# A change to a kernel

A Trainium2 kernel in Tile for eight cores. Each change is traced through the code before it is run; then its result is given, and at the end why.

## The inputs

From the reference program:

~~~python
D_MODEL = 2048
BATCH = 1
SEQ = 256
DEPTH = 2
N_A_LAYERS = DEPTH // 2
N_B_LAYERS = DEPTH - N_A_LAYERS
CONV_WIDTH = 31
N_HEADS = 16
HEAD_DIM = D_MODEL // N_HEADS
D_FF = -(-(8 * D_MODEL) // (3 * 256)) * 256
BRANCHES = ((128, 1), (512, 4), (2048, 16))
BLOCK = 128
RMS_EPS = 1e-6
LN_EPS = 1e-5
kernel_name = "yoco_conformer_dilated_alibi"
_drawn_inputs = setup_float32
def setup_float32(seed: int = 0) -> dict:
    key = jax.random.key(0)
    ks = jax.random.split(key, 24)
    D, F, W = D_MODEL, D_FF, CONV_WIDTH
    def dense(k, shape, fan_in):
        return jax.random.normal(k, shape, jnp.float32) * (fan_in ** -0.5)
    def gain(k, shape):
        return 1.0 + 0.02 * jax.random.normal(k, shape, jnp.float32)
    def bias(k, shape):
        return 0.02 * jax.random.normal(k, shape, jnp.float32)
    return {
        "x": jax.random.normal(ks[0], (BATCH, SEQ, D), jnp.float32),
        "a_norm_g": gain(ks[1], (N_A_LAYERS, D)),
        "conv_w1": dense(ks[2], (N_A_LAYERS, D, 2 * D), D),
        "conv_b1": bias(ks[3], (N_A_LAYERS, 2 * D)),
        "conv_dw": dense(ks[4], (N_A_LAYERS, W, D), W),
        "conv_dw_b": bias(ks[5], (N_A_LAYERS, D)),
        "conv_ln_g": gain(ks[6], (N_A_LAYERS, D)),
        "conv_ln_b": bias(ks[7], (N_A_LAYERS, D)),
        "conv_w2": dense(ks[8], (N_A_LAYERS, D, D), D),
        "conv_b2": bias(ks[9], (N_A_LAYERS, D)),
        "kv_norm_g": gain(ks[10], (D,)),
        "w_k": dense(ks[11], (D, D), D),
        "w_v": dense(ks[12], (D, D), D),
        "b_norm_g": gain(ks[13], (N_B_LAYERS, D)),
        "w_q": dense(ks[14], (N_B_LAYERS, D, D), D),
        "w_o": dense(ks[15], (N_B_LAYERS, D, D), D),
        "ffn_norm_g": gain(ks[16], (DEPTH, D)),
        "ffn_w_gate": dense(ks[17], (DEPTH, D, F), D),
        "ffn_w_up": dense(ks[18], (DEPTH, D, F), D),
        "ffn_w_down": dense(ks[19], (DEPTH, F, D), F),
        "final_norm_g": gain(ks[20], (D,)),
    }
def setup_float32(seed=0):
    import zlib
    import numpy as np
    out = dict(_drawn_inputs(seed))
    spreads = {}
    factors = {'a_norm_g': 3.868,
     'conv_b1': 3.753,
     'conv_ln_g': 3.528,
     'conv_ln_b': 4.124,
     'kv_norm_g': 7.289,
     'b_norm_g': 8.0,
     'ffn_norm_g': 3.105,
     'final_norm_g': 2.864}
    for name, (base, spread) in spreads.items():
        noise = np.random.default_rng([zlib.crc32(name.encode()), seed]).standard_normal(out[name].shape)
        drawn = base * np.exp(spread * noise) if base else spread * noise
        out[name] = __import__('jax').numpy.asarray(drawn.astype(out[name].dtype))
    for name, factor in factors.items():
        out[name] = (out[name] * factor).astype(out[name].dtype)
    return out
def setup_inputs():
    return {k: jnp.asarray(v).astype(jnp.bfloat16) for k, v in setup_float32(0).items()}
~~~

## The kernel

This version passes the check below. Parts that the changes do not touch are left out, as marked.

~~~python
import numpy as np
from concourse import mybir
import concourse.bass as bass
BF = mybir.dt.bfloat16
F16 = mybir.dt.float16
F32 = mybir.dt.float32
A = mybir.ActivationFunctionType
OP = mybir.AluOpType
AX = mybir.AxisListType
ET = mybir.EngineType
NC = 8
D = 2048
FF = 704
W = 31
WP = 25
P = 128
CORES = ("core_a", "core_b", "hbm")
def input_shard_spec():
    last3 = (None, None, CORES)
    return {
        "conv_dw": last3,
        "conv_dw_b": (None, CORES),
# ... lines 23 to 32 left out
        "ffn_w_up": last3,
        "ffn_w_down": (None, CORES, None),
    }
def _bias_table():
    q = np.arange(128, 256)[:, None]
    k = np.arange(256)[None, :]
    d = q - k
    mult = ((d <= 128).astype(np.float64) + (d % 4 == 0) + (d % 16 == 0)) * (d >= 0)
    lnm = np.log(np.maximum(mult, 1.0))
    out = np.zeros((8, 128, 2, 256), np.float32)
    for h in range(16):
        slope = 2.0 ** (-8.0 * (h + 1) / 16)
        out[h // 2, :, h % 2, :] = np.where(mult > 0, lnm - slope * d, -1e30)
    return out.reshape(8 * 128, 512)
def kernel(tc, ins, outs):
    nc = tc.nc
    V, S, T, G, SY = nc.vector, nc.scalar, nc.tensor, nc.gpsimd, nc.sync
# ... lines 50 to 65 left out
    with tc.sbuf_pool(name="sb", bufs=1) as pool, tc.psum_pool(name="ps", bufs=8) as pp:
        def sb(shape, dt, name, tag=None, bufs=None):
            kw = {}
            if tag:
                kw["tag"] = tag
            if bufs:
                kw["bufs"] = bufs
            return pool.tile(shape, dt, name=name, **kw)
        def bank(dt=F32):
            return pp.tile([P, 512] if dt == F32 else [P, 1024], dt, name="bank", tag="bank")
        def per_t(shape, dt, name):
            return [sb(shape, dt, f"{name}{t}") for t in range(2)]
# ... lines 78 to 91 left out
        with tc.collective(replica_groups=[list(range(8))], shared_outs=shared, sems=32) as cc, \
                tc.manual_schedule(engines={ET.PE, ET.DVE, ET.Activation, ET.Pool, ET.SP}):
            sem_i = [0]
            def send(dst, src, **pat):
                s = cc.sems[sem_i[0]]
                sem_i[0] += 1
                inc = cc.remote_dma_broadcast_einops(dst, src, remote_sem=s, **pat)
                cc.wait_inc(s, inc, acquire=[dst])
            wq_hist = []
            hold = [None]
            def after(ins_, other, why):
                tc.add_manual_dep(ins_, other.name,
                                  mybir.DependencyInfo(mybir.DependencyClass.Sync, mybir.DependencyReason.DATA),
                                  reason=why)
            deep = [3]
            rec = {}
            def wload(out, in_):
                depth = deep[0]
                ins_ = SY.dma_start(out=out, in_=in_).ins
                if hold[0] is not None:
                    after(ins_, hold[0], "leave the rings to the exchanges")
                    hold[0] = None
                if len(wq_hist) >= depth:
                    after(ins_, wq_hist[-depth], "keep the DMA rings shallow")
                wq_hist.append(ins_)
            warm = sb([P, 1], F32, "warm")
            V.memset(warm[:], 0.0)
            def table(func):
                S.activation(out=warm[:], in_=warm[:], func=func)
            x_sb = [sb([P, D], BF, f"x{t}", tag=f"xs{t}") for t in range(2)]
            k16 = sb([P, 496], F16, "k16")
            VR = [sb([P, P], BF, f"VR{i}") for i in range(5)]
            rows = {}
            pos = [0, 0, 0, 0, 0]
            def vload(eng, name, ap, n, which=0):
                rows[name] = (which, pos[which])
                eng.dma_start(out=VR[which][pos[which]:pos[which] + n, :], in_=ap)
                pos[which] += n
            ident16 = k16[:, 0:128]
            S.dma_start(out=ident16, in_=c16_d[:, 0:128])
            k32 = sb([P, P], F32, "k32")
            dwb = sb([1, 256], BF, "dwb")
            pidg = G.partition_id()
            vload(G, "b1a", ins["conv_b1"][:, bass.ds(pidg * 256, 256)].rearrange("o (c p) -> (o c) p", p=P), 2, 2)
            vload(G, "b1g", ins["conv_b1"][:, bass.ds(pidg * 256 + D, 256)].rearrange("o (c p) -> (o c) p", p=P), 2, 2)
            G.dma_start(out=dwb[:], in_=ins["conv_dw_b"][:, :])
            vload(G, "lng", ins["conv_ln_g"].rearrange("o (c p) -> (o c) p", p=P), 2, 4)
            vload(G, "lnb", ins["conv_ln_b"].rearrange("o (c p) -> (o c) p", p=P), 2, 4)
            vload(G, "b2", ins["conv_b2"].rearrange("o (c p) -> (o c) p", p=P), 2, 4)
            vload(G, "fg", ins["ffn_norm_g"].rearrange("o (c p) -> (o c) p", p=P), 4, 4)
            def late_loads():
                vload(G, "bg", ins["b_norm_g"].rearrange("o (k p) -> (o k) p", p=P), 16, 3)
                vload(G, "kvg", ins["kv_norm_g"].rearrange("(k p) -> k p", p=P), 16, 3)
            w1v = ins["conv_w1"][0].rearrange("(k p) f -> p k f", p=P)
            w1 = []
            def load_x(t):
                for hf in range(2):
                    (S if (t, hf) == (0, 1) else SY).dma_start(out=x_sb[t][:, 1024 * hf:1024 * hf + 1024],
                                 in_=ins["x"][0, t * P:(t + 1) * P, 1024 * hf:1024 * hf + 1024])
            load_x(0)
            vload(S, "ag", ins["a_norm_g"].rearrange("o (k p) -> (o k) p", p=P), 16)
            vload(S, "dw", ins["conv_dw"].rearrange("o i (c p) -> (o i c) p", p=P), 2 * W, 1)
            table(A.Silu)
            for c in range(4):
                w = sb([P, 4, 512], BF, f"w1_{c}", tag=f"wq{c}")
                for d, n in ((0, 4),) if c < 3 else ((0, 2), (2, 2)):
                    for g in (1, 0):
                        SY.dma_start(out=w[:, d:d + n, 256 * g:256 * g + 256],
                                     in_=w1v[:, 4 * c + d:4 * c + d + n, bass.ds(pid * 256 + D * g, 256)])
                w1.append(w)
            load_x(1)
            w2 = []
            w2v = ins["conv_w2"][0].rearrange("(k p) f -> p k f", p=P)
            for c in range(2):
                w = sb([P, 8, 256], BF, f"w2_{c}", tag=f"wq{4 + c}")
                for d in range(2):
                    wload(w[:, 4 * d:4 * d + 4, :], w2v[:, 8 * c + 4 * d:8 * c + 4 * d + 4, :])
                w2.append(w)
            def load_gu(l, g, depth, part=None):
                gv = ins["ffn_w_gate"][l].rearrange("(k p) f -> p k f", p=P)
                uv = ins["ffn_w_up"][l].rearrange("(k p) f -> p k f", p=P)
                c0, n, kk = ((0, 256, 4), (256, 448, 2))[g]
                deep[0] = depth
                halves = [sb([P, 8, 2 * n], BF, f"gu{l}_{g}{c}", tag=f"gu{g}{c}") for c in range(2)]
                todo = [(c, d, h) for c in range(2) for d in range(0, 8, kk) for h in range(2)]
                def some(m):
                    for c, d, h in todo[:m]:
                        ks = slice(8 * c + d, 8 * c + d + kk)
                        wload(halves[c][:, d:d + kk, h * n:(h + 1) * n], (gv, uv)[h][:, ks, c0:c0 + n])
                    del todo[:m]
                if part is None:
                    some(len(todo))
                    return halves
                some(part)
                return halves, some
            gu0a, more0 = load_gu(0, 0, 4, 5)
            gu = [gu0a, None]
            dn_more = []
            def load_dn(l):
                w = sb([P, 6, D], BF, f"dn{l}", tag="dn")
                todo = [(hf, k) for hf in range(2) for k in range(6)]
                def some(m):
                    for hf, k in todo[:m]:
                        r_ = k * P if k < 5 else FF - P
                        wload(w[:, k, 1024 * hf:1024 * hf + 1024],
                              ins["ffn_w_down"][l, r_:r_ + P, 1024 * hf:1024 * hf + 1024])
                    del todo[:m]
                some(12 if l == 0 else 11)
                if l == 1:
                    dn_more.append(some)
                return w
            mhalf = sb([P, 1], F32, "mhalf")
            V.memset(mhalf[:], -0.5)
            eps6 = sb([P, 1], F32, "eps6")
            V.memset(eps6[:], 1e-6)
            oneb = sb([P, P], BF, "oneb")
            V.memset(oneb[:], 1.0)
            invd = sb([P, 1], BF, "invd")
            V.memset(invd[:], 1.0 / D)
            ucv = sb([P, 2, 30 + 256], F16, "ucv")
            V.memset(ucv[:, :, 0:30], 0.0)
            def small(name, n=1):
                return sb([P, n], F32, name, tag=f"sm_{name}", bufs=2)
            def work(name, dt=F32, n=256, bufs=2):
                return sb([P, n], dt, name, tag=f"wk_{name}", bufs=bufs)
            def rsqrt(dst, src):
                n = src.shape[0]
                G.tensor_tensor(out=dst, in0=src, in1=mhalf[0:n, :], op=OP.pow)
            identb = sb([P, P], BF, "identb")
            V.tensor_copy(identb[:], ident16)
            VT = [None] * 5
            def vtrans(i):
                n = pos[i]
                vb = bank(BF)
                T.transpose(vb[:, 0:n], VR[i][0:n, :], identb[0:n, 0:n])
                VT[i] = sb([P, n], F32, f"VT{i}")
                V.tensor_copy(VT[i][:], vb[:, 0:n])
            def vec(name, i=0, n=1):
                w_, r_ = rows[name]
                return VT[w_][:, r_ + i:r_ + i + n]
            xo = sb([P, 2, 256], BF, "xo")
            diag = sb([P, 2, W, P], BF, "diag", tag="dn")
            xgT = sb([P, 16, 256], F16, "xgT", tag="xgT")
            ssx = [sb([P, 2], F32, f"ssx{t}") for t in range(2)]
            rBx = [None, None]
            dgx = [None, None]
            cps = [None, None]
            ps1 = [None, None]
            def x_trans_pe(t, k0, k1):
                tb = bank(BF)
                for k in range(k1 - k0):
                    T.transpose(tb[:, k * P:(k + 1) * P], x_sb[t][:, (k0 + k) * P:(k0 + k + 1) * P], identb[:])
                return tb
            def x_trans(t, k0, k1, eng):
                x_trans_ev(t, k0, k1, eng, x_trans_pe(t, k0, k1))
            def x_trans_ev(t, k0, k1, eng, tb):
                n = k1 - k0
                if eng is V:
                    V.tensor_tensor(out=xgT[:, k0:k1, t * P:(t + 1) * P],
                                    in0=tb[:, 0:n * P].rearrange("p (k n) -> p k n", k=n),
                                    in1=vec("ag", k0, n).unsqueeze(2).to_broadcast([P, n, P]), op=OP.mult)
                else:
                    for k in range(n):
                        S.activation(out=xgT[:, k0 + k, t * P:(t + 1) * P], in_=tb[:, k * P:(k + 1) * P],
                                     func=A.Copy, scale=vec("ag", k0 + k))
            def warm_up(n):
                wz = bank()
                for i in range(n):
                    T.matmul(wz[:, 0:P], lhsT=oneb[:], rhs=oneb[:], start=True, stop=True)
            def x_sq(t):
                for hf in range(2):
                    S.activation(out=r7[t][:, 1024 * hf:1024 * hf + 1024].bitcast(BF), in_=x_sb[t][:, 1024 * hf:1024 * hf + 1024],
                                 func=A.Square, scale=float(D) ** -0.5, accum_out=ssx[t][:, hf:hf + 1])
            def x_ms(t):
                ms = small("ms")
                V.tensor_scalar(out=ms[:], in0=ssx[t][:, 0:1], scalar1=ssx[t][:, 1:2], scalar2=1e-6, op0=OP.add, op1=OP.add)
                dgx[t] = small("rs")
                rsqrt(dgx[t][:], ms[:])
            def x_dg(t):
                dg = work("dg", F16, P)
                V.tensor_scalar(out=dg[:], in0=ident16, scalar1=dgx[t][:], scalar2=None, op0=OP.mult)
                dgx[t] = dg
            def x_own(t):
                G.tensor_copy(xo[:, t, :], x_sb[t][:, bass.ds(pidg * 256, 256)])
            def x_rB(t):
                ps = bank()
                T.matmul(ps[:, 0:P], lhsT=oneb[:], rhs=dgx[t][:], start=True, stop=True)
                rB = sb([P, P], F32, "rB", tag="rB", bufs=2)
                S.activation(out=rB[:], in_=ps[:, 0:P], func=A.Copy)
                rBx[t] = rB
            def taps(eng, lst):
                for c, i in lst:
                    if eng is S:
                        S.activation(out=diag[:, c, i, :], in_=identb[:], func=A.Copy, scale=vec("dw", 2 * i + c))
                    else:
                        eng.tensor_scalar(out=diag[:, c, i, :], in0=identb[:], scalar1=vec("dw", 2 * i + c), scalar2=None, op0=OP.mult)
            def w1_mm(t, cs, half=None):
                if ps1[t] is None:
                    ps1[t] = bank()
                for ch in cs:
                    order = [(kt, m) for kt in range(4 * ch, 4 * ch + 4) for m in (2, 3, 0, 1)]
                    if half is not None:
                        order = order[8 * half:8 * half + 8]
                    elif ch == 3:
                        order[8:] = [(kt, m) for m in (2, 3, 0, 1) for kt in (14, 15)]
                    for kt, m in order:
                            T.matmul(ps1[t][:, m * P:(m + 1) * P], lhsT=w1[ch][:, kt % 4, m * P:(m + 1) * P],
                                     rhs=xgT[:, kt, t * P:(t + 1) * P], start=(kt == 0 and m == 2), stop=(kt == 15),
                                     skip_group_check=True)
            def glu(t):
# ... lines 302 to 318 left out
            def conv_mm(t, cs=(0, 1)):
                if cs[0] == 0:
                    cps[t] = bank()
                    T.matmul(cps[t][:, 0:256], lhsT=oneb[0:1, :], rhs=dwb[:], start=True, stop=False, skip_group_check=True)
                pc = cps[t]
                n = W if t == 0 else WP
                for c in cs:
                    for i in range(n):
                        T.matmul(pc[:, c * P:(c + 1) * P], lhsT=ucv[:, c, t * P + i:t * P + i + P], rhs=diag[:, c, i, :],
                                 start=False, stop=(i == W - 1), skip_group_check=True)
            cv = {}
            def conv_dve(t, taps_):
# ... lines 331 to 335 left out
                for i in taps_:
                    for c in range(2):
                        src = ucv[:, c, t * P + i:t * P + i + P]
                        acc = cv["acc"][c]
                        if i == WP:
                            V.tensor_scalar(out=acc, in0=src, scalar1=vec("dw", 2 * i + c), scalar2=None, op0=OP.mult)
                        else:
                            V.scalar_tensor_tensor(out=cv["fin"][:, c * P:(c + 1) * P] if i == W - 1 else acc, in0=src,
                                                   scalar=vec("dw", 2 * i + c), in1=acc, op0=OP.mult, op1=OP.add)
            def conv_join(t):
                for c in range(2):
                    T.matmul(cps[t][:, c * P:(c + 1) * P], lhsT=cv["fin"][:, c * P:(c + 1) * P], rhs=ident16,
                             start=False, stop=True, skip_group_check=True)
            def conv_stats(t):
                pc = cps[t]
                bs = sb([P, 6], F32, "bs", tag="bs", bufs=2)
                V.bn_stats(out=bs[:], in_=pc[:, 0:256])
                mv = small("mv", 2)
                V.bn_aggr(out=mv[:], in_=bs[:])
                mvi = V.scalar_tensor_tensor(out=mv[:, 1:2], in0=mv[:, 0:1], scalar=mv[:, 0:1], in1=mv[:, 1:2], op0=OP.mult, op1=OP.add)
                rec['mv', t] = mvi.ins
                send(r0[t][:], mv[:], repeat="R p f -> S p R f")
# ... lines 358 to 374 left out
            def ln_mm(t):
                zc, dl = lnp[t]
                tb = bank()
                for c in range(2):
                    T.matmul(tb[:, c * P:(c + 1) * P], lhsT=zc[:, c * P:(c + 1) * P], rhs=dl[:], start=True, stop=True)
                lnp[t] = tb
            def ln_b(t):
                tb = lnp[t]
                zs = work("zs", F16)
                for c in range(2):
                    rec['zs', t] = S.activation(out=zs[:, c * P:(c + 1) * P], in_=tb[:, c * P:(c + 1) * P], func=A.Silu,
                                 scale=vec("lng", c), bias=vec("lnb", c)).ins
                    if t == 0:
                        send(r1[t][:, :, c * P:(c + 1) * P], zs[:, c * P:(c + 1) * P], repeat="R p f -> S p R f")
                if t == 1:
                    send(r1[t][:], zs[:], repeat="R p f -> S p R f")
            hh = [[None, None] for _ in range(4)]
            def square(h32):
                sq = work("sq", BF)
                S.activation(out=sq[:], in_=h32, func=A.Square)
                return sq
            def stats(sq, dst):
                pst = bank()
                for c in range(2):
                    T.matmul(pst[:, 0:1], lhsT=sq[:, c * P:(c + 1) * P], rhs=invd[:], start=(c == 0), stop=(c == 1))
                sp = small("sp")
                V.tensor_scalar(out=sp[:], in0=pst[:, 0:1], scalar1=1e-6 / NC, scalar2=None, op0=OP.add)
                send(dst[:], sp[:], repeat="R p f -> S p R f")
# ... lines 403 to 419 left out
                pay = work("pay", F16)
                for c in range(2):
                    V.tensor_scalar(out=h1[:, c * P:(c + 1) * P], in0=ps[:, c * P:(c + 1) * P], scalar1=vec("b2", c),
                                    scalar2=None, op0=OP.add)
                for c in range(2):
                    rec['p2', t] = V.tensor_scalar(out=pay[:, c * P:(c + 1) * P], in0=h1[:, c * P:(c + 1) * P], scalar1=vec("fg", c),
                                    scalar2=None, op0=OP.mult).ins
                send(r2[t][:], pay[:], repeat="R p f -> S p R f")
                hh[1][t] = h1
                return square(h1[:])
            def rstd_a(s_):
                s = small("st")
                V.tensor_reduce(out=s[:], in_=s_[:].rearrange("p r o -> p o r"), axis=AX.X, op=OP.add)
                rs = small("rs")
                rsqrt(rs[:], s[:])
                return rs
            def rstd_b(rs):
                dg = work("dg", F16, P)
                V.tensor_scalar(out=dg[:], in0=ident16, scalar1=rs[:], scalar2=None, op0=OP.mult)
                return dg
            def rstd_bcast(dg):
                ps = bank()
                T.matmul(ps[:, 0:P], lhsT=oneb[:], rhs=dg[:], start=True, stop=True)
                rB = sb([P, P], F32, "rB", tag="rB", bufs=2)
                S.activation(out=rB[:], in_=ps[:, 0:P], func=A.Copy)
                return rB
            def act_rhs(r, kt):
                return r[:, kt // 2, (kt % 2) * P:(kt % 2 + 1) * P]
            act = [None, None]
            last_mm = [None]
            GU = {"g0": (0, (0, 128)), "u0": (0, (256, 384)), "gx": (1, (256, 384)), "ux": (1, (640, 768)),
                  "g1": (1, (0, 128)), "u1": (1, (512,))}
            def gu_mm(r, wt, name, regs=(0, 1), ps=None):
                tl_, cols = GU[name]
                ps = ps or bank()
                for reg, col in enumerate(cols):
                    if reg not in regs:
                        continue
                    for kt in range(16):
                        T.matmul(ps[:, reg * P:(reg + 1) * P], lhsT=wt[tl_][kt // 8][:, kt % 8, col:col + P],
                                 rhs=act_rhs(r, kt), start=(kt == 0), stop=(kt == 15))
                return ps
            pair = [None, None]
            def gu_pair(r, wt, kts):
                if kts[0] == 0:
                    pair[:] = [bank(), bank()]
                for kt in kts:
                    for b_, name in enumerate(("gx", "ux")):
                        tl_, cols = GU[name]
                        for reg, col in enumerate(cols):
                            T.matmul(pair[b_][:, reg * P:(reg + 1) * P], lhsT=wt[tl_][kt // 8][:, kt % 8, col:col + P],
                                     rhs=act_rhs(r, kt), start=(kt == 0 and reg == 0), stop=(kt == 15), skip_group_check=True)
            gst = {}
            def both(rB):
                return rB[:].unsqueeze(1).to_broadcast([P, 2, P])
            def halves2(ap):
                return ap.rearrange("p (a n) -> p a n", a=2)
            def gu_ev(t, ps, name, rB):
                at = act[t]
                if name in ("g0", "g1", "gx"):
                    g = work("g")
                    s = work("s")
                    gst[t, name] = s
                    V.tensor_tensor(out=halves2(g[:]), in0=halves2(ps[:, 0:256]), in1=both(rB), op=OP.mult)
                    S.activation(out=s[:], in_=g[:], func=A.Tanh, scale=0.5)
                    if name == "gx":
                        w = work("w")
                        gst[t, "w"] = w
                        V.tensor_tensor(out=w[0:64, 0:P], in0=ps[64:128, P:2 * P], in1=rB[64:128, :], op=OP.mult)
                        V.scalar_tensor_tensor(out=s[64:128, P:2 * P], in0=s[0:64, P:2 * P], scalar=1.0, in1=g[0:64, P:2 * P],
                                               op0=OP.add, op1=OP.mult)
                        V.scalar_tensor_tensor(out=s[:, 0:P], in0=s[:, 0:P], scalar=1.0, in1=g[:, 0:P],
                                               op0=OP.add, op1=OP.mult)
                    else:
                        V.scalar_tensor_tensor(out=s[:], in0=s[:], scalar=1.0, in1=g[:], op0=OP.add, op1=OP.mult)
                elif name == "u0":
                    u = work("u")
                    V.tensor_tensor(out=halves2(u[:]), in0=halves2(ps[:, 0:256]), in1=both(rB), op=OP.mult)
                    V.scalar_tensor_tensor(out=at[:, 0:2 * P], in0=gst[t, "g0"][:], scalar=0.5, in1=u[:],
                                           op0=OP.mult, op1=OP.mult)
                elif name == "ux":
                    u = work("u")
                    w = gst[t, "w"]
                    s = gst[t, "gx"]
                    V.tensor_tensor(out=u[0:64, 0:P], in0=ps[64:128, 0:P], in1=rB[64:128, :], op=OP.mult)
                    V.tensor_tensor(out=u[64:128, 0:P], in0=ps[0:64, P:2 * P], in1=rB[0:64, :], op=OP.mult)
                    V.tensor_tensor(out=u[64:128, P:2 * P], in0=ps[64:128, P:2 * P], in1=rB[64:128, :], op=OP.mult)
                    V.tensor_tensor(out=w[64:128, P:2 * P], in0=ps[0:64, 0:P], in1=rB[0:64, :], op=OP.mult)
                    V.scalar_tensor_tensor(out=at[:, 4 * P:5 * P], in0=s[:, 0:P], scalar=0.5, in1=u[:, 0:P],
                                           op0=OP.mult, op1=OP.mult)
                    V.scalar_tensor_tensor(out=at[64:128, 5 * P:6 * P], in0=s[64:128, P:2 * P], scalar=0.5,
                                           in1=u[64:128, P:2 * P], op0=OP.mult, op1=OP.mult)
                else:
                    w = gst[t, "w"]
                    V.tensor_tensor(out=w[64:128, 0:P], in0=ps[0:64, 0:P], in1=rB[0:64, :], op=OP.mult)
                    V.tensor_tensor(out=w[0:64, P:2 * P], in0=ps[64:128, 0:P], in1=rB[64:128, :], op=OP.mult)
                    V.scalar_tensor_tensor(out=at[:, 2 * P:4 * P], in0=gst[t, "g1"][:], scalar=0.5, in1=w[:],
                                           op0=OP.mult, op1=OP.mult)
            def new_act(t):
                act[t] = sb([P, 6 * P], F16, "act", tag="act", bufs=2)
                G.memset(act[t][0:64, 5 * P:6 * P], 0.0)
            ev = [0]
            def evac(dst, src):
                ev[0] ^= 1
                if ev[0]:
                    rec['ev'] = V.tensor_copy(dst, src).ins
                else:
                    rec['ev'] = S.activation(out=dst, in_=src, func=A.Copy).ins
            dsrc = [None, None]
            kord = [(0, 1, 4, 5, 2, 3)]
            def dn0(t, w, bs=(0, 1, 2, 3)):
                if bs[0] == 0:
                    dsrc[t] = sb([P, 16 * P], F16, f"s3_{t}", tag=f"xs{t}")
                src = dsrc[t]
                pss = [bank() for b in bs]
                for kts in (kord[0][:4], kord[0][4:]):
                    for b, ps in zip(bs, pss):
                        for j in range(4):
                            ct = 4 * b + j
                            for kt in kts:
                                T.matmul(ps[:, j * P:(j + 1) * P], lhsT=w[:, kt, ct * P:(ct + 1) * P],
                                         rhs=act[t][:, kt * P:(kt + 1) * P], start=(kt == kord[0][0] and j == 0), stop=(kt == kord[0][5]),
                                         skip_group_check=True)
                        if kts[-1] == kord[0][5]:
                            evac(src[:, b * 512:(b + 1) * 512], ps[:])
                if bs[-1] == 3:
                    send(r3[t][:], src[:].rearrange("p (s f) -> p s f", s=8), rearrange="R p S f -> S p R f")
            def reduce0(t):
                ps = bank()
                for R in range(8):
                    T.matmul(ps[:, 0:256], lhsT=ident16, rhs=r3[t][:, R, :], start=(R == 0), stop=(R == 7))
                h2 = hh[1][t]
                pay = work("pay", F16)
                V.tensor_tensor(out=h2[:], in0=ps[:, 0:256], in1=hh[1][t][:], op=OP.add)
                rec['p4', t] = V.tensor_copy(pay[:], h2[:]).ins
                send(r4[t][:], pay[:], repeat="R p f -> S p R f")
                hh[2][t] = h2
                return square(h2[:])
            wqkv = {}
            def load_qkv(which, cs=(0, 1)):
                kv = ins["w_k"].rearrange("(k p) f -> p k f", p=P)
                vv = ins["w_v"].rearrange("(k p) f -> p k f", p=P)
                qv = ins["w_q"][0].rearrange("(k p) f -> p k f", p=P)
                for src, nm, a in ((kv, "k", 2), (qv, "q", 0), (vv, "v", 4)):
                    if nm not in which:
                        continue
                    for c in cs:
                        w = sb([P, 8, 256], BF, f"w{nm}{c}", tag=f"wq{a + c}")
                        for d in range(2):
                            wload(w[:, 4 * d:4 * d + 4, :], src[:, 8 * c + 4 * d:8 * c + 4 * d + 4, :])
                        wqkv[a + c] = w
            def fold_qkv(i, ks):
                w = wqkv[i]
                nm = "bg" if i < 2 else "kvg"
                for k in ks:
                    if k % 8 > 4:
                        S.activation(out=w[:, k, :].bitcast(F16), in_=w[:, k, :], func=A.Copy, scale=vec(nm, (i % 2) * 8 + k))
                        continue
                    V.tensor_scalar(out=w[:, k, :].bitcast(F16), in0=w[:, k, :], scalar1=vec(nm, (i % 2) * 8 + k),
                                    scalar2=None, op0=OP.mult)
            qT = sb([P, 2, 256], F16, "qT")
            kT = sb([P, 2, 256], F16, "kT")
            vv_ = [sb([P, 256], F16, f"v{t}") for t in range(2)]
            def qk_mm(t, a):
                ps = bank()
                for c in range(2):
                    for kt in range(16):
                        w = wqkv[2 * a + kt // 8]
                        T.matmul(ps[:, c * P:(c + 1) * P], lhsT=w[:, kt % 8, c * P:(c + 1) * P].bitcast(F16),
                                 rhs=act_rhs(r4[t], kt), start=(kt == 0), stop=(kt == 15))
                return ps
            def qk_ev(t, a, ps, rB):
                dst = (qT, kT)[a]
                V.tensor_tensor(out=dst[:, :, t * P:(t + 1) * P], in0=ps[:, 0:256].rearrange("p (a n) -> p a n", a=2),
                                in1=rB[:].unsqueeze(1).to_broadcast([P, 2, P]), op=OP.mult)
            vps = [None, None]
            def v_mm(t, kts):
                if vps[t] is None:
                    vps[t] = bank()
                for kt in kts:
                    T.matmul(vps[t][:, 0:256], lhsT=act_rhs(r4[t], kt), rhs=wqkv[4 + kt // 8][:, kt % 8, :].bitcast(F16),
                             start=(kt == 0), stop=(kt == 15))
            def v_ev(t, rs):
                V.tensor_scalar(out=vv_[t][:], in0=vps[t][:, 0:256], scalar1=rs[:], scalar2=None, op0=OP.mult)
            def scores(t):
                nk = (t + 1) * P
                pss = []
                for h in range(2):
                    ps = bank()
                    T.matmul(ps[:, 0:nk], lhsT=qT[:, h, t * P:(t + 1) * P], rhs=kT[:, h, 0:nk], start=True, stop=True)
                    pss.append(ps)
                lg = sb([P, 2, 256], F32, "lg", tag="lg", bufs=1)
                pe = sb([P, 2, 256], F32, "pe", tag="pe", bufs=1)
                pn = sb([P, 2, 256], F16, "pn", tag="pn", bufs=2)
                nm = small("nm", 2)
                den = small("den", 2)
                rd = small("rd", 2)
                for h in range(2):
                    V.scalar_tensor_tensor(out=lg[:, h, 0:nk], in0=pss[h][:, 0:nk], scalar=float(P) ** -0.5,
                                           in1=btab[:, h, 256 - nk:256], op0=OP.mult, op1=OP.add)
                    V.tensor_reduce(out=nm[:, h:h + 1], in_=lg[:, h, 0:nk], axis=AX.X, op=OP.max, negate=True)
                    S.activation(out=pe[:, h, 0:nk], in_=lg[:, h, 0:nk], func=A.Exp, bias=nm[:, h:h + 1],
                                 accum_out=den[:, h:h + 1])
                for h in range(2):
                    V.reciprocal(out=rd[:, h:h + 1], in_=den[:, h:h + 1])
                    V.tensor_scalar(out=pn[:, h, 0:nk], in0=pe[:, h, 0:nk], scalar1=rd[:, h:h + 1], scalar2=None, op0=OP.mult)
                return pn
            pvt = [None, None]
            def pv_t(t, pn):
                tb = bank(F16)
                nb = t + 1
                for h in range(2):
                    for kb in range(nb):
                        T.transpose(tb[:, (h * nb + kb) * P:(h * nb + kb + 1) * P], pn[:, h, kb * P:(kb + 1) * P], ident16)
                pT = work("pT", F16, 512)
                S.activation(out=pT[:, 0:2 * nb * P], in_=tb[:, 0:2 * nb * P], func=A.Copy)
                pvt[t] = pT
            def pv(t):
                pT = pvt[t]
                nb = t + 1
                ps = bank()
                for h in range(2):
                    for kb in range(nb):
                        T.matmul(ps[:, h * P:(h + 1) * P], lhsT=vv_[kb][:, h * P:(h + 1) * P],
                                 rhs=pT[:, (h * nb + kb) * P:(h * nb + kb + 1) * P], start=(kb == 0), stop=(kb == nb - 1))
                at = work("att", F16)
                rec['att', t] = V.tensor_copy(at[:], ps[:, 0:256]).ins
                send(r5[t][:], at[:], repeat="R p f -> S p R f")
            def load_wo():
                w = sb([P, 16, 256], BF, "wo", tag="xgT")
                v = ins["w_o"][0].rearrange("(k p) f -> p k f", p=P)
                for c in range(4):
                    wload(w[:, 4 * c:4 * c + 4, :], v[:, 4 * c:4 * c + 4, :])
                return w
            wops = [None, None]
            def wo_mm(t, w, cs):
                if wops[t] is None:
                    wops[t] = bank()
                ps = wops[t]
                for c in cs:
                    for kt in range(16):
                        T.matmul(ps[:, c * P:(c + 1) * P], lhsT=w[:, kt, c * P:(c + 1) * P], rhs=act_rhs(r5[t], kt),
                                 start=(kt == 0), stop=(kt == 15))
            def wo_out(t):
                ps = wops[t]
                h3 = work("u")
                pay = work("pay", F16)
                V.tensor_tensor(out=h3[:], in0=ps[:, 0:256], in1=hh[2][t][:], op=OP.add)
                for c in range(2):
                    rec['p6', t] = V.tensor_scalar(out=pay[:, c * P:(c + 1) * P], in0=h3[:, c * P:(c + 1) * P],
                                                   scalar1=vec("fg", 2 + c), scalar2=None, op0=OP.mult).ins
                send(r6[t][:], pay[:], repeat="R p f -> S p R f")
                h3h = work("h3h", F16)
                V.tensor_copy(h3h[:], h3[:])
                return square(h3[:]), h3h
            def tok_res(t, h3h):
                tb = bank(F16)
                for c in range(2):
                    T.transpose(tb[:, c * P:(c + 1) * P], h3h[:, c * P:(c + 1) * P], ident16)
                h3t = work("h3t", F16)
                V.tensor_copy(h3t[:], tb[:, 0:256])
                send(r6b[t][:], h3t[:], rearrange="R (S t) c -> S (R t) c")
            def dn1_out(t, c0, n, src, ps):
                if c0 == 1792:
                    S.activation(out=src[:, c0:c0 + n], in_=ps[:, 0:n], func=A.Copy)
                elif t == 1 and c0 == 1536:
                    V.tensor_copy(src[:, c0:c0 + n], ps[:, 0:n])
                else:
                    evac(src[:, c0:c0 + n], ps[:, 0:n])
                if t == 1 and c0 in (512, 1536, 1792):
                    h_ = {512: slice(0, 1024), 1536: slice(1024, 1792), 1792: slice(1792, 2048)}[c0]
                    send(r7[t][:, h_], src[:, h_], rearrange="R (S t) c -> S (R t) c")
            def dn1(t, w, bs=(0, 1, 2, 3)):
                if bs[0] == 0:
                    dsrc[t] = sb([P, D], F16, f"s7_{t}", tag=f"xs{t}")
                src = dsrc[t]
                blk = [(512 * b, 512) for b in bs]
                if t == 1:
                    blk[3:] = [(1536, 256), (1792, 256)]
                for grp in ((blk[:2], blk[2:]) if len(blk) > 2 else (blk,)):
                    pss = [bank() for b in grp]
                    for kts in (kord[0][:4], kord[0][4:]) if grp[0][0] == 0 else (kord[0],):
                        for (c0, n), ps in zip(grp, pss):
                            for kt in kts:
                                T.matmul(ps[:, 0:n], lhsT=act[t][:, kt * P:(kt + 1) * P], rhs=w[:, kt, c0:c0 + n],
                                         start=(kt == kord[0][0]), stop=(kt == kord[0][5]))
                            if kts[-1] == kord[0][5]:
                                dn1_out(t, c0, n, src, ps)
                if t == 0 and bs[-1] == 3:
                    send(r7[t][:], src[:], rearrange="R (S t) c -> S (R t) c")
            fps = [None, None]
            frs = [None, None]
            def final_gain():
                ps = bank()
                T.matmul(ps[:, 0:256], lhsT=k16[0:8, 368:496], rhs=g8[:], start=True, stop=True)
                S.activation(out=gF[:], in_=ps[:, 0:256], func=A.Copy)
            def final_b(t, js):
                if js[0] == 0:
                    fps[t] = bank()
                    T.matmul(fps[t][:, 0:256], lhsT=ident16, rhs=r6b[t][:], start=True, stop=False, skip_group_check=True)
                ps = fps[t]
                for j in js:
                    T.matmul(ps[:, 0:256], lhsT=k16[:, 240 - 16 * j:368 - 16 * j], rhs=r7[t][:, 256 * j:256 * j + 256],
                             start=False, stop=(j == 7), skip_group_check=True)
                if js[-1] == 7:
                    ss = small("fss")
                    sj = work("fsj", BF)
                    S.activation(out=sj[:], in_=ps[:, 0:256], func=A.Square, accum_out=ss[:])
                    frs[t] = ss
            def final_c(t):
                p2 = bank()
                T.matmul(p2[:, 0:1], lhsT=k32[:], rhs=frs[t][:], start=True, stop=True)
                og = work("fog")
                V.tensor_tensor(out=og[:], in0=fps[t][:, 0:256], in1=gF[:], op=OP.mult)
                ms = small("fms")
                ob = work("fob", BF)
                if t == 1:
                    S.activation(out=ms[:], in_=p2[:, 0:1], func=A.Sqrt, bias=eps6[:])
                    rs = small("frs")
                    V.reciprocal(out=rs[:], in_=ms[:])
                    V.tensor_scalar(out=ob[:], in0=og[:], scalar1=rs[:], scalar2=None, op0=OP.mult)
                else:
                    V.tensor_scalar(out=ms[:], in0=p2[:, 0:1], scalar1=1e-6, scalar2=None, op0=OP.add)
                    rs = small("frs")
                    rsqrt(rs[:], ms[:])
                    V.tensor_scalar(out=ob[:], in0=og[:], scalar1=rs[:], scalar2=None, op0=OP.mult)
                if t == 0:
                    send(r8[t], ob[:], repeat="R (j t) c -> S (R t) (j c)", sizes={"j": 8})
                else:
                    for hf in range(4):
                        send(r8[t][:, 512 * hf:512 * hf + 512], ob[32 * hf:32 * hf + 32, :],
                             repeat="R (j t) c -> S (R t) (j c)", sizes={"j": 2})
            def store(t):
                for i, (c0, c1) in enumerate(((0, 2048),) if t == 0 else ((0, 512), (512, 1024), (1024, 1536), (1536, 2048))):
                    (SY, S)[i % 2].dma_start(out=out[0, t * P:(t + 1) * P, c0:c1], in_=r8[t][:, c0:c1])
            warm_up(26)
            tl = [(c, i) for c in range(2) for i in range(W)]
            x_sq(0)
            xt = [x_trans_pe(0, 0, 4)]
            vtrans(0)
            xt += [x_trans_pe(0, 4, 8), x_trans_pe(0, 8, 12), x_trans_pe(0, 12, 16)]
            x_trans_ev(0, 0, 4, V, xt[0])
            x_trans_ev(0, 4, 8, V, xt[1])
            x_ms(0)
            x_trans_ev(0, 8, 12, S, xt[2])
            x_trans_ev(0, 12, 16, V, xt[3])
            x_dg(0)
            vtrans(1)
            V.tensor_scalar(out=vec("dw", 0, 2 * W), in0=vec("dw", 0, 2 * W), scalar1=0.5, scalar2=None, op0=OP.mult)
            taps(V, tl[:4])
            w1_mm(0, [0, 1])
            vtrans(2)
            x_rB(0)
            b1gh = sb([P, 2], F32, "b1gh")
            taps(V, tl[4:11])
            taps(S, tl[19:23])
            w1_mm(0, [2])
            V.tensor_scalar(out=b1gh[:], in0=vec("b1g", 0, 2), scalar1=0.5, scalar2=None, op0=OP.mult)
            taps(V, tl[11:17])
            taps(S, tl[23:28])
            taps(G, tl[30:40])
            w1_mm(0, [3])
            glu(0)
            taps(S, tl[54:])
            taps(V, tl[17:19] + tl[28:30] + tl[40:54])
            x_own(0)
            x_own(1)
            x_trans(1, 0, 8, S)
            x_trans(1, 8, 16, V)
            conv_mm(0)
            conv_stats(0)
            vtrans(4)
            x_sq(1)
            hold[0] = rec['mv', 0]
            more0(3)
            gu[1], more1 = load_gu(0, 1, 4, 1)
            x_ms(1)
            w1_mm(1, [0, 1])
            w1_mm(1, [2], 0)
            ln_a(0)
            ln_mm(0)
            x_dg(1)
            w1_mm(1, [2], 1)
            ln_b(0)
            x_rB(1)
# ... lines 805 to 858 left out
            fold_qkv(2, range(8))
            kord[0] = (4, 5, 2, 3, 0, 1)
            gu_mm(r2[1], gu, "gx", (1,), gx)
            rB1 = rstd_bcast(dg)
# ... lines 863 to 988 left out
~~~

## The check

Each version is built for the chip and then run in the instruction-level simulator with its race detector on. The run must end, and the outputs must be finite and agree with the reference within bounds. A version can fail by a data race, a semaphore race, a deadlock, NaN or inf, wrong values, a read of memory that it has not written, or a refusal by the build. The simulator fills memory that was never written with NaN and refuses most reads of bytes that still belong to an earlier tile. Tile gives a tile its slot at its first write; tiles of one tag take their slots in the order in which the code first writes them, while other ready work may be reordered; a deadlock over slots is found when the kernel is built. The race detector takes semaphore waits and drains, with what follows from them, as order. Queue order serves between TensorE's matmuls and transposes, except in the row-tile case below; on another engine it does not order a compute instruction's write after an earlier compute instruction's read, whatever the distance. It also counts as data races, when nothing orders them, two engines on one PSUM bank and 32-partition quadrant, reads included; two matmuls from different row tiles of one tiling mode into one bank and quadrant; and two Pool instructions in which different Q7 cores both read or both write the same 16 partitions, the cores being counted from each operand's start partition. A wait on an engine's compute instruction covers its earlier compute instructions. Most reads of SBUF or PSUM bytes last written under another tensor's name are refused, padding included.

## Change 1, to the kernel above

~~~diff
--- before.py
+++ after.py
@@ -192,9 +192,10 @@
                 todo = [(hf, k) for hf in range(2) for k in range(6)]
                 def some(m):
                     for hf, k in todo[:m]:
+                        lo = 64 if k == 5 else 0
                         r_ = k * P if k < 5 else FF - P
-                        wload(w[:, k, 1024 * hf:1024 * hf + 1024],
-                              ins["ffn_w_down"][l, r_:r_ + P, 1024 * hf:1024 * hf + 1024])
+                        wload(w[lo:P, k, 1024 * hf:1024 * hf + 1024],
+                              ins["ffn_w_down"][l, r_ + lo:r_ + P, 1024 * hf:1024 * hf + 1024])
                     del todo[:m]
                 some(12 if l == 0 else 11)
                 if l == 1:
@@ -517,7 +518,6 @@
                                            op0=OP.mult, op1=OP.mult)
             def new_act(t):
                 act[t] = sb([P, 6 * P], F16, "act", tag="act", bufs=2)
-                G.memset(act[t][0:64, 5 * P:6 * P], 0.0)
             ev = [0]
             def evac(dst, src):
                 ev[0] ^= 1
@@ -537,8 +537,9 @@
                         for j in range(4):
                             ct = 4 * b + j
                             for kt in kts:
-                                T.matmul(ps[:, j * P:(j + 1) * P], lhsT=w[:, kt, ct * P:(ct + 1) * P],
-                                         rhs=act[t][:, kt * P:(kt + 1) * P], start=(kt == kord[0][0] and j == 0), stop=(kt == kord[0][5]),
+                                lo = 64 if kt == 5 else 0
+                                T.matmul(ps[:, j * P:(j + 1) * P], lhsT=w[lo:P, kt, ct * P:(ct + 1) * P],
+                                         rhs=act[t][lo:P, kt * P:(kt + 1) * P], start=(kt == kord[0][0] and j == 0), stop=(kt == kord[0][5]),
                                          skip_group_check=True)
                         if kts[-1] == kord[0][5]:
                             evac(src[:, b * 512:(b + 1) * 512], ps[:])
@@ -701,7 +702,8 @@
                     for kts in (kord[0][:4], kord[0][4:]) if grp[0][0] == 0 else (kord[0],):
                         for (c0, n), ps in zip(grp, pss):
                             for kt in kts:
-                                T.matmul(ps[:, 0:n], lhsT=act[t][:, kt * P:(kt + 1) * P], rhs=w[:, kt, c0:c0 + n],
+                                lo = 64 if kt == 5 else 0
+                                T.matmul(ps[:, 0:n], lhsT=act[t][lo:P, kt * P:(kt + 1) * P], rhs=w[lo:P, kt, c0:c0 + n],
                                          start=(kt == kord[0][0]), stop=(kt == kord[0][5]))
                             if kts[-1] == kord[0][5]:
                                 dn1_out(t, c0, n, src, ps)
~~~

### Trace

1. The diff, hunk by hunk.
   - `load_dn`: for `k == 5`, the DMA writes only partitions 64 to 127 of `w[:, 5, ...]` (tag `dn`, shared with `diag`), from DRAM rows starting at `r_ + 64`.
   - `new_act`: the Pool memset of `act[t][0:64, 5P:6P]` goes (tag `act`, two slots).
   - `dn0`: for `kt == 5`, both operands start at partition 64, so K = 64. It writes the PSUM banks `pss`.
   - `dn1`: the same cut, with `act` stationary and `w` moving.
   - No semaphore, tag or shape of a tile changes.

2. Which rows does the shortened load fetch? `FF` is 704 and `P` is 128.
   - First trip, `k = 0`: `r_ = 0`, `lo = 0`, source rows 0 to 127, as before.
   - Middle trip, `k = 4`: `r_ = 512`, rows 512 to 639.
   - Last, `k = 5`: `r_ = 704 - 128 = 576` and `lo = 64`, so rows 640 to 703 land on partitions 64 to 127.
   - The old load put rows 576 to 703 on partitions 0 to 127, so partition 64 held row 640 already. Row-to-partition placement is unchanged.
   - Source `[64, 1024]` and destination `[64, 1024]` agree for `hf = 0` and `hf = 1`, and the end, 704, is in bounds.
   - Rows 576 to 639 were also loaded as `k = 4`, and were multiplied by the zeros of the memset. Their contribution was zero, so dropping them leaves the sum unchanged.

3. Does the activation side hold the same 64 features on the same partitions? The `ux` branch writes `out=at[64:128, 5 * P:6 * P]` from `s[64:128, P:2 * P]` and `u[64:128, P:2 * P]`. That is exactly the half that `act[t][lo:P, 5P:6P]` reads. Columns 0 to 2P come from `u0` (128 partitions), 2P to 4P from the last branch, and 4P to 5P from `ux` on all partitions. Every element the matmuls read has a writer under the name `act`. The half without a writer, `[0:64, 5P:6P]`, is outside each shortened operand.

4. Does any other printed read touch the unwritten halves?
   - `act` is read in `dn0` and `dn1`; `gu_ev` only writes it.
   - The `dn` weight is read in the same two functions, through `w[lo:P, kt, ...]`, for both layers.
   - In `dn1` with `t == 1` the blocks become `(1536, 256)` and `(1792, 256)`, yet they pass through the same inner loop with `lo`. So do the `(kord[0],)` groups.
   - `diag` bytes from the former tenant of the `dn` slot sit under `w[0:64, 5, :]`, unread in these functions.
   - Lines 805 to 858 and 863 to 988 are left out, so a further reader there cannot be excluded from the page.

5. Is a K = 64 matmul at partition 64 legal? In `dn0`, `lhsT` is `[64, 128]` and `rhs` is `[64, 128]`. In `dn1` they are `[64, 128]` and `[64, n]` with n of 512 or 256. Both operands start at partition 64, and the output starts at partition 0. The Trainium skill on TensorE says the row position follows where the operands start in SBUF, with 0, 32, 64 and 96 allowed. The dtypes, BF against F16, are those of the neighbouring matmuls.

6. Does the accumulation survive a row-tiled member? With `kord[0] = (0, 1, 4, 5, 2, 3)`, the first pass covers kt 0, 1, 4, 5 and the second 2, 3. `start` falls on kt = 0 with `j == 0`, and `stop` on kt = 3.
   - After `kord[0] = (4, 5, 2, 3, 0, 1)` the start is kt = 4 and the stop kt = 1. Neither printed order begins or ends with 5.
   - The output still covers all 128 partitions in each case, because M is 128. Cutting K changes neither the written quadrants nor the zero region.
   - In `dn0` bank b, j = 0, kt = 0 clears the bank. Then j = 1, 2, 3 overwrite where bits are clear and add afterwards. The kt = 5 matmul adds in columns already written by kt = 0 or 4 of the same j.

7. Is there a row-tile conflict in one bank? The check counts two matmuls from different row tiles of one tiling mode into one bank and quadrant.
   - In a `dn0` bank the members are five full-height matmuls per j and one 64-row matmul at row 64. The four kt = 5 matmuls all sit on the same row tile.
   - No 64-row matmul at row 0 enters the bank. The full-height ones belong to another mode, and they share array rows 64 to 127 with it.
   - Does the mixture itself have a precedent that exposes the same rule? `conv_mm` opens its bank with `lhsT=oneb[0:1, :]`, K = 1, then adds K = 128 matmuls to it. That mixes heights in a bank too, though at row 0 rather than 64. The named condition needs two different tiles of one mode, which neither bank has.
   - `dn1` banks have one kt = 5 matmul each, so not even a pair of short ones.
   - Evacuation follows the last kt and is a dependency on the bank tile, as before.

8. What leaves with the memset? It was the first write of each `act` tile, made by Pool. The first write now comes from VectorE in `gu_ev`, for example `at[:, 0:2 * P]`. The tag has two slots. Layer 0 takes one for each t; layer 1's tiles need the earlier tiles released by their `dn0` reads.
   - `gu_ev` for layer 1 depends on exchanges that follow `dn0`, `reduce0` and attention, so the release precedes the request in the data flow.
   - Moving first writes later than `new_act` cannot make the request earlier. The wait that Pool carried for the slot now falls on VectorE's first write, generated from the same tile tracking.
   - No printed instruction waited on the memset other than readers of `act`, whose VectorE producers remain.

9. Does the `dn` slot still order the new DMA against `diag`? The first write of the tile is `(hf, k) = (0, 0)`, full height, in both layers. For layer 1, `some(11)` leaves `(1, 5)` for `dn_more`, whose closure uses the same `lo`. The depth chain through `wq_hist` has the same count of entries. The 64-partition DMA signals completion as any other does.

10. Weighing: the feature rows match, the dropped terms were products with zero, and each shortened operand has a writer. The riskiest new access is the K = 64 matmul at row 64 accumulating among full-height ones. It is closed by `lo = 64 if kt == 5 else 0`, which gives every short matmul of a bank the same row tile. What remains is an unseen reader in the omitted lines, or stricter handling of mixed heights. The forecast is a pass.

Verdict before the run: it passes the check (chance of passing: 86 in 100).

### Result

The version passed the check.

## Why change 1 passed

A near version read memory that it had not written, or went out of bounds:

~~~text
concourse.bass_interp.WorkerFailure: Worker process crashed during simulation: 1 (exit code 1), 2 (exit code 1), 3 (exit code 1), 4 (exit code 1), 5 (exit code 1), 6 (exit code 1), 7 (exit code 1), 8 (exit code 1)
Worker 1 raised RuntimeError: Attempt to read data for sbuf tensor dn1_1867 (id: 180) accessed memory that's partially uninitialized
(The other workers' errors are in this exception's `raised`, and on stderr.)
~~~

From that version to this one:

~~~diff
--- before.py
+++ after.py
@@ -519,5 +519,4 @@
             def new_act(t):
                 act[t] = sb([P, 6 * P], F16, "act", tag="act", bufs=2)
-                G.memset(act[t][0:64, 5 * P:6 * P], 0.0)
             ev = [0]
             def evac(dst, src):
@@ -704,5 +703,6 @@
                         for (c0, n), ps in zip(grp, pss):
                             for kt in kts:
-                                T.matmul(ps[:, 0:n], lhsT=act[t][:, kt * P:(kt + 1) * P], rhs=w[:, kt, c0:c0 + n],
+                                lo = 64 if kt == 5 else 0
+                                T.matmul(ps[:, 0:n], lhsT=act[t][lo:P, kt * P:(kt + 1) * P], rhs=w[lo:P, kt, c0:c0 + n],
                                          start=(kt == kord[0][0]), stop=(kt == kord[0][5]))
                             if kts[-1] == kord[0][5]:
~~~

The load now leaves partitions 0 to 63 of `w[:, 5, :]` unwritten in both `dn` tiles, so every reader of slice 5 has to skip them. The easiest place to miss is `dn1`, a second reader written separately from `dn0`, with the weight as moving operand. There `lo = 64 if kt == 5 else 0` shortens both operands to `act[t][lo:P, ...]` and `w[lo:P, kt, c0:c0 + n]`.

The near version had the short load but read `rhs=w[:, kt, c0:c0 + n]` at full height in `dn1`. Its run stopped with a read of "sbuf tensor dn1_1867" that is "partially uninitialized". The name fits the layer 1 tile, `f"dn{l}"` with l = 1. The kt = 5 matmul in `dn1` is the reader, since only slice 5 lacks rows and no other read of the weight differs between the two versions. The zeros still written into `act` by the memset there did not help: a zero factor does not make an unwritten operand readable.

With both functions shortened, nothing printed reads `act[t][0:64, 5P:6P]`, so dropping the memset is safe too. The sum is unchanged because rows 576 to 639 had been multiplied by zeros. The deciding rule, that unwritten bytes may as a rule not be read, comes from the check and the message.

On a chip. No chip run of this version is shown, and a pass in the simulator leaves that open.

The trace in hindsight. The forecast was right. Steps 3 and 4 decided it: they matched each shortened operand to its writer and covered both readers of the `dn` tile, including the `(kord[0],)` groups. Recounted: 704 - 128 = 576, plus 64 gives 640, so 64 rows end at 704; kt = 3 and kt = 1 close the two printed orders. One sentence of step 4 is false: `diag` takes 2 * 31 * 128 = 7936 elements per partition, while slice 5 of the `dn` weight starts at element 5 * 2048 = 10240, so no `diag` bytes lie under `w[0:64, 5, :]`; the conclusion that those bytes must not be read stands. The result settles the doubts about an unseen reader in the omitted lines and about short matmuls at row 64 among full-height ones, the latter for the simulator only. Step 4 named its reliance on left-out lines; step 8's account of slot release between layers also leans on calls that are not printed.

To carry over. When a load is cut to the rows that matter, list every reader of that tile, in each function and with the tile as either operand, and check that each skips the unwritten rows; zeros in the other operand do not make them readable.
